# A change to a kernel

A Trainium2 kernel in Tile. Each change is traced through the code before it is run; then its result is given, and at the end why.

## The inputs

From the reference program:

~~~python
D_MODEL = 1024
BATCH = 1
SEQ = 2048
DEPTH = 1
ATTN_HEADS = 8
HEAD_DIM = 64
ATTN_WIDTH = ATTN_HEADS * HEAD_DIM
GMLP_GROUPS = 4
GMLP_GROUP_DIM = 128
GMLP_WIDTH = GMLP_GROUPS * GMLP_GROUP_DIM
MIX_WIDTH = ATTN_WIDTH + GMLP_WIDTH
IN_WIDTH = 3 * ATTN_WIDTH + 2 * GMLP_WIDTH
CHUNK = 128
WINDOW_DILATIONS = ((128, 1), (512, 4), (2048, 16))
BLOCK = 128
D_FF = 4 * D_MODEL
EPS = 1e-6
kernel_name = "hybrid_dilated_attn_gmlp_block"
_first_inputs = setup_inputs
_narrow_inputs = setup_inputs
_drawn_inputs = setup_inputs
def setup_inputs(seed: int = 0) -> dict:
    key = jax.random.key(seed)
    ks = jax.random.split(key, 16)
    f32 = jnp.float32
    def nrm(k, shape, scale):
        return jax.random.normal(k, shape, f32) * scale
    L = DEPTH
    return {
        "x": jax.random.normal(ks[0], (BATCH, SEQ, D_MODEL), f32),
        "norm1_g": 1.0 + nrm(ks[1], (L, D_MODEL), 0.02),
        "w_in": nrm(ks[2], (L, D_MODEL, IN_WIDTH), D_MODEL ** -0.5),
        "q_norm_g": 1.0 + nrm(ks[3], (L, HEAD_DIM), 0.02),
        "k_norm_g": 1.0 + nrm(ks[4], (L, HEAD_DIM), 0.02),
        "ln_v_g": 1.0 + nrm(ks[5], (L, GMLP_GROUPS, GMLP_GROUP_DIM), 0.02),
        "ln_v_b": nrm(ks[6], (L, GMLP_GROUPS, GMLP_GROUP_DIM), 0.02),
        "w_spatial": nrm(ks[7], (L, GMLP_GROUPS, CHUNK, CHUNK), CHUNK ** -0.5),
        "b_spatial": 1.0 + nrm(ks[8], (L, GMLP_GROUPS, CHUNK), 0.1),
        "attn_out_g": 1.0 + nrm(ks[9], (L, ATTN_WIDTH), 0.02),
        "gmlp_out_g": 1.0 + nrm(ks[10], (L, GMLP_WIDTH), 0.02),
        "w_out": nrm(ks[11], (L, MIX_WIDTH, D_MODEL), MIX_WIDTH ** -0.5),
        "norm2_g": 1.0 + nrm(ks[12], (L, D_MODEL), 0.02),
        "w_ff1": nrm(ks[13], (L, D_MODEL, D_FF), D_MODEL ** -0.5),
        "w_ff2": nrm(ks[14], (L, D_FF, D_MODEL), D_FF ** -0.5),
    }
def setup_inputs(seed=0):
    import zlib
    import numpy as np
    out = dict(_first_inputs(seed))
    spreads = {}
    factors = {'q_norm_g': 4.551,
     'k_norm_g': 5.818,
     'ln_v_g': 8.0,
     'ln_v_b': 8.0,
     'attn_out_g': 5.419,
     'gmlp_out_g': 5.092,
     'norm2_g': 3.817}
    for name, (base, spread) in spreads.items():
        noise = np.random.default_rng([zlib.crc32(name.encode()), seed]).standard_normal(out[name].shape)
        drawn = base * np.exp(spread * noise) if base else spread * noise
        out[name] = __import__('jax').numpy.asarray(drawn.astype(out[name].dtype))
    for name, factor in factors.items():
        out[name] = (out[name] * factor).astype(out[name].dtype)
    return out
def setup_inputs(seed=0):
    out = dict(_narrow_inputs(seed))
    wider = {'ln_v_g': 4.29, 'ln_v_b': 4.1, 'b_spatial': 3.53, 'attn_out_g': 3.97, 'gmlp_out_g': 3.99}
    for name, times in wider.items():
        mean = out[name].mean()
        out[name] = (mean + times * (out[name] - mean)).astype(out[name].dtype)
    return out
def setup_inputs(seed=0):
    import zlib
    import numpy as np
    out = dict(_drawn_inputs(seed))
    spreads = {}
    factors = {}
    for name, (base, spread) in spreads.items():
        noise = np.random.default_rng([zlib.crc32(name.encode()), seed]).standard_normal(out[name].shape)
        drawn = base * np.exp(spread * noise) if base else spread * noise
        out[name] = __import__('jax').numpy.asarray(drawn.astype(out[name].dtype))
    for name, factor in factors.items():
        out[name] = (out[name] * factor).astype(out[name].dtype)
    return out
~~~

## The kernel

This version passes the check below. Parts that the changes do not touch are left out, as marked.

~~~python
from contextlib import ExitStack
import concourse.bass as bass
import concourse.tile as tile
from concourse import mybir
from concourse.masks import make_identity
from concourse._compat import with_exitstack
F32 = mybir.dt.float32
F32R = mybir.dt.float32r
AF = mybir.ActivationFunctionType
ALU = mybir.AluOpType
AX = mybir.AxisListType
PSUM = bass.MemoryType.PSUM
DRAM = bass.MemoryType.DRAM
P = 128
S = 2048
D = 1024
H = 8
HD = 64
AW = H * HD
GW = 512
NG = 4
DFF = 4096
EPS = 1e-6
NT = S // P
# ... lines 25 to 35 stand in the diff
GEAT = 13
TML = 3
X0S = (-4, 9, 15, 20)
A0T, RTG = 1, ("m", "a", "rb")
WUL = (-2, -1, 2, 3, 7, 8, 13, 14)
# ... lines 41 to 64 left out
class Halves:
    def __init__(self, *tiles):
        self.tiles = [t.rearrange("p (k t) -> p k t", k=4) for t in tiles]
    def __getitem__(self, at):
        rows, k, cols = at
        if isinstance(k, slice):
            return self.tiles[k.start // 4][rows, :, cols]
        return self.tiles[k // 4][rows, k % 4, cols]
# ... lines 73 to 99 left out
):
# ... lines 101 to 103 left out
    w_in = w_in[0]
    w_out = w_out[0]
    w_ff1 = w_ff1[0]
    w_ff2 = w_ff2[0]
    out = out[0]
# ... lines 109 to 116 stand in the diff
    de_d = dram.tile([H, S], F32, name="de_d")
    ge_d = dram.tile([2, P, GW], F32, name="ge_d")
    at_d = dram.tile([AW, S], F32, name="at_d")
    x1_d = [dram.tile([512, D], F32, name=f"x1_d{b}") for b in range(S // 512)]
    A_OF = {1: ("11", "22", ALU.add), 2: ("21", "22", ALU.add), 3: ("11", None, None), 4: ("22", None, None),
# ... lines 122 to 124 left out
    C_OF = {1: (("11", ALU.add), ("22", ALU.add)), 2: (("21", ALU.add), ("22", ALU.subtract)),
            3: (("12", ALU.add), ("22", ALU.add)), 4: (("11", ALU.add), ("21", ALU.add)),
            5: (("11", ALU.subtract), ("12", ALU.add)), 6: (("22", ALU.add),), 7: (("11", ALU.add),)}
    h_d = [dram.tile([8, P, 4, 512], F32, name=f"h_d{b}") for b in range(2)]
# ... lines 129 to 138 left out
    def few(pool, n, tag, bufs=1, dtype=F32, fill=64):
        return pool.tile([P, fill // bufs], dtype, tag=tag, name=tag, bufs=bufs)[:, :n]
    def split_sb(dst_hi, dst_lo, raw, scale=None, on_pool=False):
        if on_pool and scale is not None:
            en.gpsimd.tensor_scalar(raw, raw, scale, None, ALU.mult)
            scale = None
        if scale is None:
            en.scalar.activation(dst_hi, raw, AF.Copy)
            (en.gpsimd if on_pool else en.vector).tensor_tensor(dst_lo, raw, f32(dst_hi), ALU.subtract)
        else:
            en.scalar.activation(dst_hi, raw, AF.Copy, scale=scale)
            en.vector.scalar_tensor_tensor(dst_lo, raw, scale, f32(dst_hi), ALU.mult, ALU.subtract)
    def split_ps(dst_hi, dst_lo, ps):
        en.scalar.activation(dst_hi, ps, AF.Copy)
        en.vector.tensor_tensor(dst_lo, ps, f32(dst_hi), ALU.subtract)
    def inv_rms(dst, ssq, n):
        en.vector.tensor_scalar(dst, ssq, 1.0 / n, EPS, ALU.mult, ALU.add)
        en.gpsimd.tensor_tensor(dst, dst, expo[: dst.shape[0], : dst.shape[1]], ALU.pow)
    def inv_rms_n(pool, dst, ssq, n, name):
        w = dst.shape[1]
# ... lines 159 to 161 left out
        en.scalar.activation(dst, v, AF.Sqrt)
        en.vector.reciprocal(dst, dst)
        en.vector.tensor_tensor(a, dst, dst, ALU.mult)
        en.vector.scalar_tensor_tensor(a, v, -0.5, a, ALU.mult, ALU.mult)
        en.vector.scalar_tensor_tensor(dst, a, 1.5, dst, ALU.add, ALU.mult)
    def gemm3(ps, pairs, by_pass=False):
        n = len(pairs)
        if by_pass:
            every = [(ah, bh) for ah, _, bh, _ in pairs]
            every += [p for ah, al, bh, bl in pairs for p in ((al, bh), (ah, bl))]
            for i, (a, b) in enumerate(every):
                en.tensor.matmul(ps, a, b, start=(i == 0), stop=(i == 3 * n - 1))
            return
        for i, (ah, al, bh, bl) in enumerate(pairs):
            en.tensor.matmul(ps, ah, bh, start=(i == 0), stop=False)
            en.tensor.matmul(ps, ah, bl, start=False, stop=False)
            en.tensor.matmul(ps, al, bh, start=False, stop=(i == n - 1))
    def load_x(t):
        xt = xrg_pool.tile([P, D], F32, tag="xt", name="xt", bufs=XRB)
        en.sync.dma_start(xt, x[t * P : (t + 1) * P, :])
        return xt
    def load_x_t(pool, pst, t, nxt=2, newton=False, tag="tr", xt=None, apart=False, into=None):
        if xt is None:
            xt = load_x(t)
        if into is None:
            xh = pool.tile([P, KD, P], F32R, tag="xh", name="xh", bufs=nxt)
            xl = pool.tile([P, KD, P], F32R, tag="xl", name="xl", bufs=nxt)
        else:
            xh, xl = into
# ... lines 191 to 200 left out
        transpose_split(pst, xt, xh, xl, tag)
# ... lines 202 to 205 left out
    def transpose_split(pst, src, dh, dl, tag="tr"):
# ... lines 207 to 212 left out
    def turn_h(pst, h, hT):
        hT3 = hT.rearrange("p (k t) -> p k t", k=KD)
        for k0 in (0, 4):
            ks = slice(k0, k0 + 4)
# ... lines 217 to 225 left out
        at = lambda name: half[int(name[0]) - 1, int(name[1]) - 1]
# ... lines 227 to 240 left out
    xrg = tc.tile_pool(name="xrg", bufs=1, side="right", reuse_waits="tile")
# ... lines 242 to 252 left out
    m16f = mk1[:, 0, 0:P].unsqueeze(1).broadcast_to([P, 4, P])
    def masks(m):
# ... lines 255 to 260 left out
        return mk[:, 0:256].unsqueeze(1).broadcast_to([P, 2, 256]), mk
# ... lines 262 to 264 left out
    def sweep1():
        if True:
            st, late = ExitStack(), ExitStack()
            wp = st.enter_context(tc.tile_pool(name="w1p", bufs=1, reuse_waits="tile"))
            xp = st.enter_context(tc.tile_pool(name="x1p", bufs=2, reuse_waits="tile"))
            pst = late.enter_context(tc.tile_pool(name="ps_t1", bufs=2, space=PSUM, side="right", reuse_waits="tile"))
            psm = st.enter_context(tc.tile_pool(name="ps_m1", bufs=4, space=PSUM, reuse_waits="tile"))
            pss = late.enter_context(tc.tile_pool(name="ps_s1", bufs=2, space=PSUM, side="right", reuse_waits="tile"))
            zh, zl = wg_tiles()
            wh = [zh] + [[wp.tile([P, AW], F32R, name=f"wh{c}_{k}") for k in range(KD)] for c in (1, 2)]
            wl = [zl] + [[wp.tile([P, AW], F32R, name=f"wl{c}_{k}") for k in range(KD)] for c in (1, 2)]
            vts = []
            for i in range(2):
                vt = wp.tile([P, H, VW], F32R, name=f"vt{i}")
                nc.gpsimd.memset(f32(vt[:, :, HD : HD + 2]), 1.0)
                vts.append(vt)
            gains = wp.tile([P, 32], F32, name="gains")
            gq, gqk = gains[:, 0:2], gains[:, 2:3]
            for half in range(2):
                rows = slice(half * HD, (half + 1) * HD)
                nc.scalar.dma_start(gq[rows, 0:1], q_norm_g[0].rearrange("(d o) -> d o", o=1))
                nc.scalar.dma_start(gq[rows, 1:2], k_norm_g[0].rearrange("(d o) -> d o", o=1))
            xs = [None] * NT
            en.pinned = PIN1
            xs[0], norm = load_x_t(xp, pst, 0, newton=True, apart=True, xt=x_0)
            with tc.tile_pool(name="stg", bufs=6, reuse_waits="tile") as stg:
                for c in range(3):
                    for k0 in range(0, KD, 2):
                        raw = stg.tile([P, 2, AW], F32, tag="wraw", name="wraw")
                        nc.sync.dma_start(
                            raw, w_in[k0 * P : (k0 + 2) * P, c * AW : (c + 1) * AW].rearrange("(k p) n -> p k n", p=P)
                        )
                        for k in (k0, k0 + 1):
                            split_sb(wh[c][k], wl[c][k], raw[:, k - k0, :], g1[:, k : k + 1], 8 * c + k in WP1)
                    if c == 0:
                        norm()
                        x_1 = load_x(1)
                        en.vector.scalar_tensor_tensor(gqk, gq[:, 0:1], HD ** -0.5, gq[:, 1:2], ALU.mult, ALU.mult)
# ... lines 303 to 305 left out
            sp = late.enter_context(tc.tile_pool(name="s1", bufs=2, side="right", reuse_waits="tile"))
            mrows = {}
            kring = sp.tile([P, NG, 1024], F32R, name="kring", bufs=1)
            def normed(ps, r):
                sq = sp.tile([P, AW], F32, tag="sq", name="sq", bufs=1)
                nc.scalar.activation(sq, ps, AF.Square, scale=r)
                ss = sp.tile([P, 2, H], F32, tag="qss", name="qss", bufs=4)
                nc.vector.tensor_reduce(ss[:, 0, :], sq.rearrange("p (h d) -> p h d", d=HD), axis=AX.X, op=ALU.add)
                inv_rms_n(sp, ss[:, 1, :], ss[:, 0, :], HD, "qnw")
                nc.vector.tensor_scalar(ss[:, 1, :], ss[:, 1, :], r, None, ALU.mult)
                qn = sp.tile([P, AW], F32, tag="qn", name="qn", bufs=2)
                nc.vector.tensor_tensor(
                    qn.rearrange("p (h d) -> p h d", d=HD),
                    ps.rearrange("p (h d) -> p h d", d=HD),
                    ss[:, 1, :].unsqueeze(2).broadcast_to([P, H, HD]),
                    ALU.mult,
                )
                return qn
            def transposed(qn, gain, hi, lo):
                pt = pst.tile([P, 4, P], F32, tag="tr", name="ps_tr")
                for j in range(4):
                    nc.tensor.transpose(pt[:, j, :], qn[:, j * P : (j + 1) * P], ident)
                if gain is None:
                    split_ps(hi, lo, pt)
                else:
# ... lines 331 to 353 stand in the diff
                    ps = pss.tile([P, 2, 256], F32, tag="sc", name="ps_sc")
                    for j, (qv, kv, mk, col) in enumerate(units[i : i + 2]):
                        order[0].matmul(ps[:, j, : mk.shape[1]], qv, kv, start=True, stop=True)
                    for j, (qv, kv, mk, col) in enumerate(units[i : i + 2]):
                        n = mk.shape[1]
                        jk = sp.tile([P, 256], F32, tag="jk", name="jk", bufs=1)
# ... lines 360 to 362 left out
            def max1(t, qhi):
                tg, pos = t % 4, t % 8
                m1 = few(sp, H, "m1", 2)
                units = []
                for h in (0, 2, 1, 3, 4, 6, 5, 7):
                    pr, hh = divmod(h, 2)
                    rows = slice(hh * HD, (hh + 1) * HD)
                    if t == 0:
                        kv, mk = kring[rows, pr, 0:P], mk_own
                    elif pos == 0:
                        kv, mk = kring[rows, pr, :].rearrange("p (b i) -> p b i", i=P)[:, 0::7, :], mk_op
                    else:
                        kv, mk = kring[rows, pr, (pos - 1) * P : (pos + 1) * P], mk_po
                    units.append((qhi[rows, pr, tg * P : (tg + 1) * P], kv, mk, h))
                maxima(m1, units)
                return m1
            def fold1(t, m1):
                pt = pst.tile([P, 4, P], F32, tag="tr", name="ps_tr")
                order[0].transpose(pt[:H, 0, :], m1, ident)
                if t % 4 == 0:
                    mrows[t // 4] = sp.tile([H, 512], F32, tag="mrow", name="mrow")
                order[1].tensor_copy(mrows[t // 4][:, t % 4 * P : (t % 4 + 1) * P], pt[:H, 0, :])
            def max4(G, m4, qhi, heads):
                half = G % 2
                units = []
                for h in heads:
                    pr, hh = divmod(h, 2)
                    rows = slice(hh * HD, (hh + 1) * HD)
                    for r in range(4):
                        if G == 0:
                            kv, mk = kring[rows, pr, r:512:4], mk_own
                        else:
                            kv, mk = kring[rows, pr, r::4], (mk_po if half == 1 else mk_op)
                        units.append((qhi[rows, pr, r::4], kv, mk, r * H + h))
                maxima(m4, units)
            def fold4(G, m4):
                pt = pst.tile([P, 4, P], F32, tag="tr", name="ps_tr")
                for r in range(4):
                    order[0].transpose(pt[:H, r, :], m4[:, r * H : (r + 1) * H], ident)
                mv = mrows[G].rearrange("p (i r) -> p r i", r=4)
                order[1].tensor_tensor(mv, pt[:H], mv, ALU.max)
# ... lines 404 to 410 stand in the diff
                G, tg = divmod(t, 4)
# ... lines 412 to 432 stand in the diff
                    fold1(t, los["m1"])
                    if tg == 3:
                        m4s[G] = sp.tile([P, 4 * H], F32, tag="m4", name="m4")
            def late4(t, n):
                G = t // 4 - 1
                if G < 0 or G not in m4s:
                    return
                tg = t % 4
                max4(G, m4s[G], qhis[G], range(tg * 2, tg * 2 + 2))
# ... lines 442 to 447 stand in the diff
                en.pinned = PINT if t < 1 else ()
                if 0 < t < NT - 1:
                    xs[t + 1] = load_x_t(xp, pst, t + 1, newton=True)
# ... lines 451 to 456 stand in the diff
                        xs[1] = load_x_t(xp, pst, 1, newton=True, xt=x_1)
# ... lines 458 to 472 stand in the diff
                late4(t, 2)
            behind(NT - 1, *last, 0)
# ... lines 475 to 482 stand in the diff
            behind(NT - 1, *last, 2)
            G = NT // 4 - 1
            nc.vector.memset(m4s[G], -3e38)
            def rest(heads):
                max4(G, m4s[G], qhis[G], heads)
                fold4(G, m4s[G])
                store_m(G, heads)
            rest(range(0, 2))
            st.close()
            def finish(pe, dve):
# ... lines 493 to 496 left out
                rest(range(RH, H))
                late.close()
            return finish
    def attention(finish, xnp, xs, tpe, wu):
        with ExitStack() as st:
            tp = st.enter_context(tc.tile_pool(name="a0", bufs=2, reuse_waits="tile"))
            cp = tp
            psm = st.enter_context(tc.tile_pool(name="ps_am", bufs=MXB, space=PSUM, reuse_waits="tile"))
            pe, act, dve, pool, sy = (InOrder(tc, e) for e in (nc.tensor, nc.scalar, nc.vector, nc.gpsimd, nc.sync))
# ... lines 506 to 531 stand in the diff
                        sy.dma_start(f32(V[1]), v_d[h].rearrange("(b i) c -> i b c", i=P))
                    else:
                        V[4] = v_tile(sp, "v4").rearrange("p (b r) c -> p b r c", r=4)
                        sy.dma_start(f32(V[4]), v_d[h].rearrange("(b i r) c -> i b r c", i=P, r=4))
                        V[16] = v_tile(sp, "v16")
                        sy.dma_start(f32(V[16]), v_d[h].rearrange("(i r) c -> i r c", r=16))
                m16 = few(tp, 16, "m16", 2)
                def group(r0, psm=psm, queue=sy):
# ... lines 540 to 546 stand in the diff
                        queue.dma_start(f32(q2[HD : HD + 1, :]), f32(nm))
                    def turn():
                        pe.transpose(ps[:16, 0, :], m16, ident)
                        later.append([0, row])
                    def reduce():
                        for j in range(4):
                            jk = tp.tile([P, P], F32, tag="jka", name="jka")
                            dve.tensor_tensor_reduce(
                                jk, ps[:, j, :], mk_own, 1.0, -3e38, ALU.add, ALU.max, accum_out=m16[:, r0 + j : r0 + j + 1]
                            )
                        if r0 == 12:
# ... lines 558 to 571 stand in the diff
            if X0S is None:
                xs[0] = next(more)(xnp)
            else:
                next(more)
            next(more)
            with tc.tile_pool(name="ps_ax", bufs=3, space=PSUM, reuse_waits="tile") as psx:
                for reduce in [group(r0, psx if r0 else psm, nc.scalar) for r0 in range(0, 16, 4)]:
                    reduce()
                due(True)
                due(True)
            next(more, None)
            sp = st.enter_context(tc.tile_pool(name="a1", bufs=2, reuse_waits="tile"))
            pss = st.enter_context(tc.tile_pool(name="ps_as", bufs=PSB, space=PSUM, reuse_waits="tile"))
            pso = st.enter_context(tc.tile_pool(name="ps_ao", bufs=8 - PSB - MXB, space=PSUM, reuse_waits="tile"))
# ... lines 586 to 594 stand in the diff
                dve.tensor_tensor(pm, pm, msk[:, :n] if len(msk.shape) == 2 else msk, ALU.add)
                ph = sp.tile([P, 512], F32R, tag="ph", name="ph", bufs=PB)
                pl = sp.tile([P, 512], F32R, tag="pl", name="pl", bufs=PB)
                act.activation(ph[:, :n], ps[:, :n], AF.Exp)
                act.activation(e[:, :n], ps[:, :n], AF.Exp)
                def split():
                    if i in LODS:
                        later.append([LOL, lambda: dve.tensor_tensor(pl[:, :n], e[:, :n], f32(ph[:, :n]), ALU.subtract)])
                    else:
                        pool.tensor_tensor(pl[:, :n], e[:, :n], f32(ph[:, :n]), ALU.subtract)
                splits.append(split)
# ... lines 606 to 608 left out
            def pv(o, v, ph, pl, first):
                pe.matmul(o[: HD + 1], v[:, 0 : HD + 1], ph, start=first, stop=False, skip_group_check=True)
                pe.matmul(o[: HD + 1], v[:, 0 : HD + 1], pl, start=False, stop=False, skip_group_check=True)
                pe.matmul(o[:HD], v[:, HD + 2 : VW], ph, start=False, stop=True, skip_group_check=True)
            def evacuate(g, dst, src):
                if g in EVA:
                    act.activation(dst, src, AF.Copy)
                else:
                    dve.tensor_copy(dst, src)
# ... lines 618 to 624 stand in the diff
                by_s = lambda t, s=16: t.rearrange("p (s i) -> p s i", s=s)
                qv, q2v = by_s(qh), by_s(q2)
                def pv1(b0, ph, pl):
                    col = 0
                    for b in (b0, b0 + 1):
# ... lines 630 to 633 left out
                        parts = [(g, 8 * w, slice(0, n if w < 3 else 8))]
                        if w == 3 and b < 15:
                            parts.append((g + 1, 0, slice(8, 16)))
                        for gg, i, cols in parts:
# ... lines 638 to 640 left out
                            o = by_s(banks[gg])[:, :, i : i + cols.stop - cols.start]
                            pv(o, V[1][:, b, :], hi[:, :, cols], lo[:, :, cols], first)
                        if w == 3:
                            later.append([EVL, lambda g=g: evacuate(
                                g, nacc[:, g * 512 : (g + 1) * 512].rearrange("p (i s) -> p s i", s=16), by_s(banks[g])
                            )])
                for b0 in range(0, 16, 2):
                    units = []
# ... lines 649 to 655 stand in the diff
                def pv4(r, c0, ph, pl):
                    if c0 == 0:
                        banks["r"] = new_bank()
                    o = by_s(banks["r"], 4)
                    col = 0
                    for cb in (c0, c0 + 1):
                        n = 64 if cb < 3 else 32
                        cs = slice(col, col + 4 * n)
                        pv(
                            o[:, :, 32 * cb : 32 * cb + n], V[4][:, cb, r, :],
                            by_s(ph[:, cs], 4), by_s(pl[:, cs], 4), cb == 0,
                        )
                        col += 4 * n
                def pv16(r, ph, pl):
                    o = banks["r"]
                    for c in range(4):
                        cs = slice(c * P, (c + 1) * P)
                        pv(o[:, cs], V[16][:, 4 * c + r, :], ph[:, cs], pl[:, cs], False)
                    def finish():
                        dve.tensor_tensor(nv[:, r], by_s(o, 4), nv[:, r], ALU.add)
                        if r == 3:
# ... lines 677 to 696 stand in the diff
                if step == X0S[0]:
                    ss = few(xnp, 2, "xss", 4)
                    xh = xnp.tile([P, KD, P], F32R, tag="xh", name="xh", bufs=1)
                    xl = xnp.tile([P, KD, P], F32R, tag="xl", name="xl", bufs=1)
                    xt = xrg_pool.tile([P, D], F32, tag="xt", name="xt", bufs=XRB)
                    sy.dma_start(xt, x[0:P, :])
                    xs[0] = xt, xh, xl, ss[:, 1:2]
                    raws["ss"] = ss
                if xs[0] is None:
                    return
                xt, xh, xl, rs = xs[0]
                for n, k0 in enumerate((0, 4)):
                    ks = slice(k0, k0 + 4)
                    if step == X0S[1 + n]:
                        ps = raws["x"] = psm.tile([P, 4, P], F32, tag="mx", name="ps_tr")
                        for k in range(4):
                            pe.transpose(ps[:, k, :], xt[:, (k0 + k) * P : (k0 + k + 1) * P], ident)
                    if step == X0S[1 + n] + 1:
                        act.activation(xh[:, ks, :], raws["x"], AF.Copy)
                    if step == X0S[1 + n] + 2:
                        dve.tensor_tensor(xl[:, ks, :], raws["x"], f32(xh[:, ks, :]), ALU.subtract)
                if step == X0S[3]:
                    xn = xnp.tile([P, D], F32, tag="xn", name="xn", bufs=1)
                    act.activation(xn, xt, AF.Square, accum_out=raws["ss"][:, 0:1])
                if step == X0S[3] + 1:
                    dve.tensor_scalar(rs, raws["ss"][:, 0:1], 1.0 / D, EPS, ALU.mult, ALU.add)
# ... lines 723 to 730 stand in the diff
                    first_x(step)
                for k in range(KD):
                    gain = g1[:, k : k + 1]
                    if step == WUL[k]:
                        raws[k] = xnp.tile([P, 512], F32, tag="wraw", name="wraw", bufs=WRB)
                        sy.dma_start(raws[k], w_in[k * P : (k + 1) * P, 3 * AW : 3 * AW + GW])
                    if step == WUH[k]:
                        act.activation(wu[k], raws[k], AF.Copy, scale=gain)
                    if step == WUH[k] + 1:
# ... lines 740 to 749 stand in the diff
                    if len(pend) > PD:
                        f, a = pend.pop(0)
# ... lines 752 to 757 stand in the diff
                    if h + 1 < H and i0 in MXAT:
                        later.append([0, group(4 * MXAT.index(i0))])
                    weights(len(jobs) * (h - H + 1) + i)
            for split in splits:
                split()
            step = len(jobs)
            for f, a in pend:
                f(*a)
                due()
                weights(step)
                step += 1
            due(True)
    def sweep2(xnp, xs, pst, wu):
        if True:
            st, late = ExitStack(), ExitStack()
            wuh, wul = [wu[:KD], wg["h"]], [wu[KD:], wg["l"]]
            w2p = tc.tile_pool(name="w2p", bufs=1, side="right", reuse_waits="tile")
            wp = w2p.__enter__()
            gp = st.enter_context(tc.tile_pool(name="s2g", bufs=1, reuse_waits="tile"))
            sp = late.enter_context(tc.tile_pool(name="s2", bufs=2, side="right", reuse_waits="tile"))
            psm = late.enter_context(tc.tile_pool(name="ps_m2", bufs=5, space=PSUM, reuse_waits="tile"))
            psr = late.enter_context(tc.tile_pool(name="ps_r2", bufs=1, space=PSUM, reuse_waits="tile"))
            woh, wol = (
                [
                    blocks([wp.tile([P, 2, 512], F32R, tag=f"wo{a}{c}{k}", name=f"wo{a}{c}{k}") for k in range(KD // 2)])
# ... lines 783 to 786 left out
            def load_w(hi, lo, src, gains, share=9):
                for k in range(KD):
                    tag, n = (("m", 2), ("a", 1), ("m", 2), ("rb", 1))[k % 4]
                    raw = sp.tile([P, 512], F32, tag=tag, name="wraw", bufs=n)
                    en.sync.dma_start(raw, src[k * P : (k + 1) * P, :])
                    split_sb(hi[k], lo[k], raw, gains[:, k : k + 1], k % share == share - 1)
            lng = gp.tile([P, GW], F32, name="lng")
            lnb = gp.tile([P, GW], F32, name="lnb")
            wsh = gp.tile([P, NG, P], F32R, name="wsh")
            wsl = gp.tile([P, NG, P], F32R, name="wsl")
            go_b = few(wp, KD + NG, "go")
            go, bsp = go_b[:, :KD], go_b[:, KD:]
            def constants():
                en.scalar.dma_start(lng, ln_v_g.rearrange("o g c -> o (g c)").broadcast_to([P, GW]))
                en.scalar.dma_start(lnb, ln_v_b.rearrange("o g c -> o (g c)").broadcast_to([P, GW]))
# ... lines 802 to 804 left out
                wsr = xnp.tile([P, GW], F32, tag="wraw", name="wsr", bufs=WRB)
                en.scalar.dma_start(wsr.rearrange("t (g s) -> t g s", g=NG), w_spatial[0].rearrange("g t s -> t g s"))
                en.gpsimd.affine_select(
                    wsr.rearrange("t (g s) -> t g s", g=NG), wsr.rearrange("t (g s) -> t g s", g=NG),
                    [[0, NG], [-1, P]], ALU.is_ge, 0.0, base=0, channel_multiplier=1,
                )
                return lambda: transpose_split(pst, wsr, wsh, wsl)
            def gemm_g(t):
                _, xh, xl, r = xs[t]
                if t >= NT - 2:
                    return None
                pg = psm.tile([P, GW], F32, tag="mm", name="ps_mm")
                gemm3(pg, [(xh[:, k, :], xl[:, k, :], wuh[1][k], wul[1][k]) for k in range(KD)])
                return pg
            def mixer(t, pg):
                _, xh, xl, r = xs[t]
                if t < NT - 2:
                    g = gp.tile([P, GW], F32, tag="gg", name="gg")
                else:
                    g = ges[t - NT + 2]
# ... lines 825 to 828 left out
                st6 = few(gp, NG * 6, "st6", 2).rearrange("p (g s) -> p g s", g=NG)
                mv = few(gp, NG * 2, "mv", 2).rearrange("p (g s) -> p g s", g=NG)
                rs = few(gp, NG, "rs", 2)
                vec = InOrder(tc, nc.vector) if LNP <= t else en.vector
                for j in range(NG):
                    vec.bn_stats(st6[:, j, :], g[:, j * P : (j + 1) * P])
                for j in range(NG):
                    vec.bn_aggr(mv[:, j, :], st6[:, j, :])
                inv_rms(rs, mv[:, :, 1], 1)
                for j in range(NG):
# ... lines 839 to 842 left out
                gh = gp.tile([P, GW], F32R, tag="gh", name="gh")
                gl = gp.tile([P, GW], F32R, tag="gl", name="gl")
                split_sb(gh, gl, g, on_pool=PG)
                pu = psm.tile([P, GW], F32, tag="mm", name="ps_mm")
# ... lines 847 to 852 left out
                pz = psm.tile([P, NG, P], F32, tag="mm", name="ps_mm")
# ... lines 854 to 892 left out
            def norm_a(s1):
                pr = psr.tile([P, 1], F32, tag="r", name="ps_r")
# ... lines 895 to 901 left out
                pm = psm.tile([P, 512], F32, tag="mm", name="ps_mm")
# ... lines 903 to 906 left out
                pa = psm.tile([P, 512], F32, tag="mm", name="ps_mm")
# ... lines 908 to 925 left out
                    sums_h(t // 2, hts.pop(t - 1), hts.pop(t), lambda: xnp.tile([P, 512], F32, tag="wraw", name="hsum", bufs=WRB), en.vector)
# ... lines 927 to 933 left out
            for t in range(NT):
# ... lines 935 to 964 left out
                if 0 < t < NT - 1:
                    pg = gemm_g(t + 1)
                    if GEAT <= t < GEAT + 2:
                        ges.append(gp.tile([P, GW], F32, tag="gg", name="ge"))
# ... lines 969 to 978 left out
    def mlp(pst, late, rest, xnp, tpe, wop, close):
# ... lines 980 to 986 left out
        with ExitStack() as st, ExitStack() as f1:
# ... lines 988 to 994 left out
            raws = in_turn(*(lambda t=t: xnp.tile([P, 1024], F32, tag=t, name="raw", bufs=1) for t in ("xh", "xl", "xn")))
            new_op = in_turn(
                *(lambda n=n: wp.tile([P, 2, 4, P], F32R, tag=f"a{n}", name="wop") for n in range(1)),
                *(lambda: xrg_pool.tile([P, 2, 4, P], F32R, tag="xt", name="wop", bufs=XRB) for _ in range(XRB)),
                *(lambda n=n: wop.tile([P, 2, 4, P], F32R, tag=f"wol1{n}", name="wop") for n in range(4)),
            )
            pairs = lambda pool, tags: blocks([pool.tile([P, 2, 512], F32R, tag=t, name="hop") for t in tags])
# ... lines 1002 to 1033 left out
            def t_raws(i, half, tiles):
                for c in range(half * NH, (half + 1) * NH, 2):
                    parts = []
                    for at in B_OF[i][:2]:
                        if at is not None:
                            fh, dh = nb(at)
                            r = next(tiles)
                            src = w_ff2[2 * c * P : (2 * c + 4) * P, dh * 512 : (dh + 1) * 512]
# ... lines 1042 to 1062 left out
                    r = xnp.tile([P, 4, P], F32, tag="wraw", name="as", bufs=WRB)
# ... lines 1064 to 1086 left out
            def ff1(j, tb, wops):
# ... lines 1088 to 1134 left out
                for i in (1, 2, 6, 7):
                    first, second, op = A_OF[i]
                    dst = c_tile() if i < 3 else f[first]
# ... lines 1138 to 1140 left out
                lambda n=n: wgp_pool.tile([P, 2, 512], F32, tag=f"zh{n}", name="raw") for n in range(4)
# ... lines 1142 to 1161 left out
            def both(pool, tag, shape, **kw):
                t = pool.tile([P, 2] + shape[1:], F32R, tag=tag, name="split", **kw)
                return [t[:, 0], t[:, 1]]
# ... lines 1165 to 1193 left out
            last = {at: max(ORDER2.index(i) for i in C_OF if any(c == at for c, _ in C_OF[i])) for at in ("11", "12", "21", "22")}
            def ff2(i, half, n, ts, s):
# ... lines 1196 to 1202 left out
                for at, op in C_OF[i]:
                    th, dh = nb(at)
                    gt = 2 * n + th
                    if gt not in accs:
                        accs[gt] = wop.tile([P, D], F32, tag=next(places), name=f"acc{gt}")
# ... lines 1208 to 1228 left out
    xnp_ = tc.tile_pool(name="xnp", bufs=1, reuse_waits="tile")
    xnp = xnp_.__enter__()
    xs, wu = [None] * NT, []
    tpe_ = tc.tile_pool(name="a0e", bufs=1, reuse_waits="tile")
    tpe = tpe_.__enter__()
# ... lines 1234 to 1248 left out
def kernel(**inputs):
# ... lines 1250 to 1256 left out
    for name in _INS:
        a = _np.ascontiguousarray(inputs[name])
        arrays[f"in_{name}_dram"] = a
        args.append(nc.dram_tensor(f"in_{name}_dram", a.shape, _mybir.dt.from_np(a.dtype), kind="ExternalInput").ap())
    for i, (shape, dtype) in enumerate(_OUTS):
        dt = _mybir.dt.from_np(_np.dtype(dtype))
        args.append(nc.dram_tensor(f"out_{i}_dram", shape, dt, kind="ExternalOutput").ap())
# ... lines 1264 to 1268 left out
~~~

## The check

Each version is built for the chip and then run in the instruction-level simulator with its race detector on. The run must end, and the outputs must be finite and agree with the reference within bounds. A version can fail by a data race, a semaphore race, a deadlock, NaN or inf, wrong values, a read of memory that it has not written, or a refusal by the build. The simulator fills memory that was never written with NaN and refuses most reads of bytes that still belong to an earlier tile. Tile gives a tile its slot at its first write; tiles of one tag take their slots in the order in which the code first writes them, while other ready work may be reordered; a deadlock over slots is found when the kernel is built.

## Change 1, to the kernel above

~~~diff
--- before.py
+++ after.py
@@ -25,11 +25,11 @@
 KD = D // P
 VW = 2 * HD + 2
 NEG = -30000.0
-PD, PB, EB, LOL, EVL = 4, 5, 4, 2, 1
+PD, PB, EB, LOL, EVL = 4, 5, 3, 1, 1
 LODS = (9, 19)
 EVA = (0, 1, 2, 3)
-MXAT = (5, 8, 11, 14)
-V1AT, V4AT = 12, 4
+MXAT = (6, 9, 11, 13)
+V1AT, V4AT, K1AT = 12, 4, 9
 XRB = 3
 X0AT = 0
 WRB, WPS = 2, 9
@@ -109,8 +109,7 @@
     f32 = lambda t: t.bitcast(F32)
     const = ctx.enter_context(tc.tile_pool(name="const", bufs=1))
     dram = ctx.enter_context(tc.tile_pool(name="dram", bufs=1, space=DRAM))
-    qt_d = dram.tile([H, P, S], F32, name="qt_d")
-    kt_d = dram.tile([H, P, S], F32, name="kt_d")
+    qt_d, kt_d, k4_d, k16_d = (dram.tile([NG, 2, P, S], F32, name=f"{n}_d") for n in ("qt", "kt", "k4", "k16"))
     v_d = dram.tile([H, S, VW], F32, name="v_d")
     mx_d = dram.tile([H, S], F32, name="mx_d")
     rd_d = dram.tile([H, S], F32, name="rd_d")
@@ -331,23 +330,27 @@
                     nc.scalar.activation(hi, pt, AF.Copy, scale=gain)
                     nc.vector.scalar_tensor_tensor(lo, pt, gain, f32(hi), ALU.mult, ALU.subtract)
             def store_t(dst, part, src, toks):
-                for hh in range(2):
-                    nc.sync.dma_start(
-                        dst[hh::2, part * HD : (part + 1) * HD, toks].rearrange("h d t -> d h t"),
-                        f32(src[hh * HD : (hh + 1) * HD]),
-                    )
-            def store_q(G):
-                for pr in range(NG):
-                    for part, src in ((0, f32(qhis[G])), (1, qlos[G])):
-                        qp = sp.tile([P, 16, 32], F32, tag="qp", name="qp", bufs=2)
-                        nc.gpsimd.tensor_copy(qp, src[:, pr, :].rearrange("p (i s) -> p s i", s=16))
-                        for hh in range(2):
-                            nc.sync.dma_start(
-                                qt_d[2 * pr + hh, part * HD : (part + 1) * HD, :].rearrange("d (s i) -> d s i", s=16)[
-                                    :, :, G * 32 : (G + 1) * 32
-                                ],
-                                qp[hh * HD : (hh + 1) * HD],
-                            )
+                nc.sync.dma_start(dst[:, part, :, toks].rearrange("g p t -> p g t"), f32(src))
+            def store_by(dst, m, G, pr, part, src):
+                end = G == NT // 4 - 1
+                n = 512 // m
+                tag = "qn" if part == 0 and end else "qp"
+                qp = sp.tile([P, AW], F32, tag=tag, name="qp", bufs=2).rearrange("p (s i) -> p s i", s=m)
+                src = f32(src).rearrange("p (i s) -> p s i", s=m)
+                if part == 0:
+                    nc.scalar.activation(qp, src, AF.Copy)
+                else:
+                    nc.gpsimd.tensor_copy(qp, src)
+                queue = nc.scalar if part == 1 and end else nc.sync
+                queue.dma_start(dst[pr, part].rearrange("p (s i) -> p s i", s=m)[:, :, G * n : (G + 1) * n], qp)
+            def store_g(G, prs):
+                cols = slice((G % 2) * 512, (G % 2 + 1) * 512)
+                for pr in prs:
+                    for part, k, q in ((0, kring[:, pr, cols], qhis[G][:, pr, :]), (1, klos[G][:, pr, :], qlos[G][:, pr, :])):
+                        store_by(qt_d, 16, G, pr, part, q)
+                        store_by(k16_d, 16, G, pr, part, k)
+                    store_by(k4_d, 4, G, pr, 0, kring[:, pr, cols])
+                    store_by(k4_d, 4, G, pr, 1, klos[G][:, pr, :])
             order = [nc.tensor, nc.vector]
             def maxima(m, units):
                 for i in range(0, len(units), 2):
@@ -404,7 +407,7 @@
             def store_m(G, heads):
                 rows = slice(heads[0], heads[-1] + 1)
                 nc.scalar.dma_start(mx_d[rows, G * 512 : (G + 1) * 512], mrows[G][rows, :])
-            qhis, qlos = {}, {}
+            qhis, qlos, klos = {}, {}, {}
             los = {}
             m4s = {}
             def behind(t, qn, kn, step):
@@ -412,21 +415,22 @@
                 if step == 0:
                     if tg == 0:
                         qhis[G] = sp.tile([P, NG, 512], F32R, tag="qhi", name="qhi")
-                        qlos[G] = sp.tile([P, NG, 512], F32, tag="qlo", name="qlo", bufs=1)
-                    los["k"] = sp.tile([P, NG, P], F32R, tag="klo", name="klo")
+                        qlos[G] = sp.tile([P, NG, 512], F32R, tag="qlo", name="qlo", bufs=1)
+                        klos[G] = sp.tile([P, NG, 512], F32R, tag="klo", name="klo", bufs=1)
                     pos = t % 8
                     toks = slice(t * P, (t + 1) * P)
                     cols = slice(tg * P, (tg + 1) * P)
                     transposed(qn, gqk, qhis[G][:, :, cols], qlos[G][:, :, cols])
-                    transposed(kn, None, kring[:, :, pos * P : (pos + 1) * P], los["k"])
-                    store_t(kt_d, 1, los["k"], toks)
+                    transposed(kn, None, kring[:, :, pos * P : (pos + 1) * P], klos[G][:, :, cols])
                     if G == NT // 4 - 1:
                         store_t(kt_d, 0, kring[:, :, pos * P : (pos + 1) * P], toks)
+                        store_t(kt_d, 1, klos[G][:, :, cols], toks)
                     elif tg == 3:
                         gt = slice(G * 512, (G + 1) * 512)
                         store_t(kt_d, 0, kring[:, :, (G % 2) * 512 : (G % 2 + 1) * 512], gt)
+                        store_t(kt_d, 1, klos[G], gt)
                     if tg == 3:
-                        store_q(G)
+                        store_g(G, range(NG))
                 elif step == 1:
                     los["m1"] = max1(t, qhis[G])
                 else:
@@ -442,6 +446,10 @@
                 if tg == 3:
                     fold4(G, m4s.pop(G))
                     store_m(G, range(H))
+            def keep_v(t, ps, r):
+                vt = vts[t % 2]
+                split_sb(vt[:, :, 0:HD], vt[:, :, HD + 2 : VW], ps.rearrange("p (h d) -> p h d", d=HD), r)
+                nc.sync.dma_start(v_d[:, t * P : (t + 1) * P, :].rearrange("h t c -> t h c"), f32(vt))
             last = None
             gsrc = w_in[:, 3 * AW + GW : 3 * AW + 2 * GW]
             for t in range(NT):
@@ -451,6 +459,9 @@
                 _, xh, xl, r = xs[t]
                 ns = []
                 for c in range(3):
+                    if c == 2 and t >= NT - 2:
+                        behind(t - 1, *last, c)
+                        continue
                     ps = psm.tile([P, AW], F32, tag="mm", name="ps_mm")
                     gemm3(ps, [(xh[:, k, :], xl[:, k, :], wh[c][k], wl[c][k]) for k in range(KD)], (t, c) in BYP)
                     if (t, c) == (0, X1AT):
@@ -458,15 +469,13 @@
                     if c < 2:
                         ns.append(normed(ps, r))
                     else:
-                        vt = vts[t % 2]
-                        split_sb(vt[:, :, 0:HD], vt[:, :, HD + 2 : VW], ps.rearrange("p (h d) -> p h d", d=HD), r)
-                        nc.sync.dma_start(v_d[:, t * P : (t + 1) * P, :].rearrange("h t c -> t h c"), f32(vt))
+                        keep_v(t, ps, r)
                     if last is not None:
                         behind(t - 1, *last, c)
                     if t == NT - 1 and c == 0:
                         wg["h"], wg["l"] = wg_tiles()
                         for k in range(KD):
-                            raw = sp.tile([P, AW], F32, tag="graw", name="graw", bufs=2)
+                            raw = sp.tile([P, AW], F32, tag="qp", name="graw", bufs=2)
                             nc.sync.dma_start(raw, gsrc[k * P : (k + 1) * P, :])
                             split_sb(wg["h"][k], wg["l"][k], raw, g1[:, k : k + 1])
                 last = ns
@@ -475,8 +484,13 @@
             for t in (NT - 2, NT - 1):
                 _, xh, xl, r = xs[t]
                 ps = psm.tile([P, AW], F32, tag="mm", name="ps_mm")
+                gemm3(ps, [(xh[:, k, :], xl[:, k, :], wh[2][k], wl[2][k]) for k in range(KD)])
+                keep_v(t, ps, r)
+            for t in (NT - 2, NT - 1):
+                _, xh, xl, r = xs[t]
+                ps = psm.tile([P, AW], F32, tag="mm", name="ps_mm")
                 gemm3(ps, [(xh[:, k, :], xl[:, k, :], wg["h"][k], wg["l"][k]) for k in range(KD)])
-                ge = sp.tile([P, GW], F32, tag="graw", name="ge")
+                ge = sp.tile([P, GW], F32, tag="qp", name="ge", bufs=2)
                 nc.scalar.activation(ge, ps, AF.Copy, scale=r)
                 nc.scalar.dma_start(ge_d[t - NT + 2], ge)
             behind(NT - 1, *last, 1)
@@ -506,26 +520,30 @@
             def v_tile(pool, tag):
                 t = pool.tile([P, 16 * VW + 32], F32R, tag=tag, name=tag, bufs=1)
                 return t[:, : 16 * VW].rearrange("p (b c) -> p b c", c=VW)
-            k2s = []
+            k2 = tpe.tile([P, S], F32R, tag="k2", name="k2", bufs=1)[: HD + 1]
+            nc.gpsimd.memset(f32(k2[HD : HD + 1, :]), 1.0)
+            ones = tp.tile([P, P], F32R, tag="ones", name="ones", bufs=1)[HD : HD + 1]
+            nc.gpsimd.memset(f32(ones), 1.0)
             def prepare(h):
+                pr, rows = h // 2, slice(h % 2 * HD, (h % 2 + 1) * HD)
                 kq = tp if h % 2 else tpe
-                ks = kq.tile([P, S], F32R, tag="ks", name="ks", bufs=1)
+                k16 = kq.tile([P, S], F32R, tag="ks", name="k16", bufs=1)
                 qh = kq.tile([P, S], F32R, tag="qh", name="qh", bufs=1)
                 q2 = kq.tile([P, S], F32R, tag="q2", name="q2", bufs=1)[: HD + 1]
-                if h < 2:
-                    k2s.append(kq.tile([P, S], F32R, tag="k2", name="k2", bufs=1)[: HD + 1])
-                    nc.gpsimd.memset(f32(k2s[h][HD : HD + 1, :]), 1.0)
-                k2 = k2s[h % 2]
-                sy.dma_start(f32(qh[0:HD, :]), qt_d[h, 0:HD, :])
-                sy.dma_start(f32(ks[0:HD, :]), kt_d[h, 0:HD, :])
-                sy.dma_start(f32(ks[HD:P, :]), kt_d[h, HD:P, :])
-                sy.dma_start(f32(q2[0:HD, :]), qt_d[h, HD:P, :])
-                sy.dma_start(f32(qh[HD:P, :]), qt_d[h, 0:HD, :])
-                sy.dma_start(f32(k2[0:HD, :]), kt_d[h, 0:HD, :])
+                both = lambda t: t[pr, :, rows, :]
+                sy.dma_start(f32(k16), both(k16_d))
+                sy.dma_start(f32(qh), qt_d[pr, 0:1, rows, :].broadcast_to([2, HD, S]))
+                sy.dma_start(f32(q2[0:HD, :]), qt_d[pr, 1, rows, :])
                 m14 = few(tp, 16, "m14", 2)
                 nc.scalar.dma_start(m14, mx_d[h].rearrange("(i r) -> i r", r=16))
                 V = {}
-                T = [ks, qh, k2, q2, V]
+                T = [qh, q2, k16, V]
+                def load_k(m):
+                    k = (tp if m == 1 else sp).tile([P, S], F32R, tag=f"k{m}", name=f"k{m}", bufs=1)
+                    T.append(k)
+                    sy.dma_start(f32(k), both(kt_d if m == 1 else k4_d))
+                    if m == 1:
+                        sy.dma_start(f32(k2[0:HD, :]), kt_d[pr, 0, rows, :])
                 def load_v(part):
                     if part == 1:
                         V[1] = v_tile(tp, "v1")
@@ -540,7 +558,7 @@
                     ps = psm.tile([P, 4, P], F32, tag="mx", name="ps_mx")
                     for j in range(4):
                         s = r0 + j
-                        pe.matmul(ps[:, j, :], qh[0:HD, s * P : (s + 1) * P], ks[0:HD, s::16], start=True, stop=True)
+                        pe.matmul(ps[:, j, :], qh[0:HD, s * P : (s + 1) * P], k16[0:HD, s * P : (s + 1) * P], start=True, stop=True)
                     def row():
                         nm = tp.tile([P, P], F32R, tag="nm", name="nm", bufs=1)[:16]
                         dve.tensor_scalar(nm, ps[:16, 0, :], -1.0, None, ALU.mult)
@@ -558,14 +576,15 @@
                             dve.tensor_tensor(m16, m16, m14, ALU.max)
                             later.append([0, turn])
                     return reduce
-                return T, group, load_v
+                return T, group, load_v, load_k
             later, splits = [], []
             def due(everything=False):
                 now = [x for x in later if everything or x[0] <= 0]
                 later[:] = [[n - 1, f] for n, f in later if not (everything or n <= 0)]
                 for _, f in now:
                     f()
-            T, group, load_v = prepare(0)
+            T, group, load_v, load_k = prepare(0)
+            load_k(1)
             load_v(1)
             act.activation(root, ones_c, AF.Exp)
             more = finish(pe, dve)
@@ -586,9 +605,9 @@
             def scores(units, msk, i):
                 ps = pss.tile([P, 512], F32, tag="sc", name="ps_as")
                 n = 0
-                for ks, k2, qh, q2, w in units:
-                    pe.matmul(ps[:, n : n + w], ks, qh, start=True, stop=False)
-                    pe.matmul(ps[:, n : n + w], k2, q2, start=False, stop=True)
+                for pairs, w in units:
+                    for j, (k, q) in enumerate(pairs):
+                        pe.matmul(ps[:, n : n + w], k, q, start=j == 0, stop=j == len(pairs) - 1)
                     n += w
                 e = sp.tile([P, 512], F32, tag="e", name="e", bufs=EB)
                 pm = ps[:, :n] if len(msk.shape) == 2 else ps.rearrange("p (a i) -> p a i", a=msk.shape[1])
@@ -618,7 +637,7 @@
             def new_bank():
                 return pso.tile([HD + 1, 512], F32, tag="o", name="ps_o")
             def head_jobs(h, T):
-                ks, qh, k2, q2, V = T
+                qh, q2, k16, V, ks, k4 = T
                 nacc = sp.tile([HD + 1, S], F32, tag="nacc", name="nacc")
                 jobs = []
                 banks = {}
@@ -649,7 +668,7 @@
                     for b in (b0, b0 + 1):
                         n = 16 if b < 15 else 8
                         kk, qq = slice(b * P, (b + 1) * P), slice(8 * b, 8 * b + n)
-                        units.append((ks[:, kk], k2[:, kk], qv[:, :, qq], q2v[:, :, qq], 16 * n))
+                        units.append((((ks[:, kk], qv[:, :, qq]), (k2[:, kk], q2v[:, :, qq])), 16 * n))
                     jobs.append((units, m16t if b0 < 14 else m16e, lambda ph, pl, b0=b0: pv1(b0, ph, pl)))
                 qv, q2v = (t.rearrange("p (c r i) -> p r c i", c=4, r=4) for t in (qh, q2))
                 nv = nacc.rearrange("p (i c r) -> p r c i", c=4, r=4)
@@ -677,20 +696,21 @@
                             sy.dma_start(de_d[h : h + 1, :], nacc[HD : HD + 1, :])
                             sy.dma_start(at_d[h * HD : (h + 1) * HD, :], nacc[:HD, :])
                     later.append([EVL, finish])
+                def three(k, q, q2):
+                    return (ones, q2[HD : HD + 1]), (k, q), (k[0:HD], q2[0:HD])
                 for r in range(4):
                     for c0 in (0, 2):
                         units = []
                         for cb in (c0, c0 + 1):
                             n = 64 if cb < 3 else 32
-                            s0 = r + cb * 512
-                            kk, qq = slice(s0, s0 + 509, 4), slice(32 * cb, 32 * cb + n)
-                            units.append((ks[:, kk], k2[:, kk], qv[:, r, :, qq], q2v[:, r, :, qq], 4 * n))
+                            kk, qq = slice(512 * r + cb * P, 512 * r + (cb + 1) * P), slice(32 * cb, 32 * cb + n)
+                            units.append((three(k4[:, kk], qv[:, r, :, qq], q2v[:, r, :, qq]), 4 * n))
                         jobs.append((units, m4t if c0 == 0 else m4e, lambda ph, pl, r=r, c0=c0: pv4(r, c0, ph, pl)))
                     units = []
                     for c in range(4):
                         s = 4 * c + r
-                        kk, qq = slice(s, None, 16), slice(s * P, (s + 1) * P)
-                        units.append((ks[:, kk], k2[:, kk], qh[:, qq], q2[:, qq], P))
+                        kk = slice(s * P, (s + 1) * P)
+                        units.append((three(k16[:, kk], qh[:, kk], q2[:, kk]), P))
                     jobs.append((units, m16f, lambda ph, pl, r=r: pv16(r, ph, pl)))
                 return jobs
             def first_x(step):
@@ -723,8 +743,8 @@
                     pool.tensor_tensor(rs, rs, expo[:, 0:1], ALU.pow)
             raws = {}
             def weights(step):
-                if step == 0:
-                    for tag in ("ks", "qh", "q2", "k2"):
+                if step in (0, 8):
+                    for tag in ("qh", "ks", "q2") if step == 0 else ("k2",):
                         w = tpe.tile([P, 4, GW], F32R, tag=tag, name="wu", bufs=1)
                         wu.extend(w[:, k, :] for k in range(4))
                 if X0S is not None:
@@ -740,10 +760,11 @@
                         dve.scalar_tensor_tensor(wu[KD + k], raws[k], gain, f32(wu[k]), ALU.mult, ALU.subtract)
             pend = []
             for h in range(H):
+                load_k(4)
                 jobs = head_jobs(h, T)
                 load_now = load_v
                 if h + 1 < H:
-                    T, group, load_v = prepare(h + 1)
+                    T, group, load_v, load_k = prepare(h + 1)
                 for i, (units, msk, fin) in enumerate(jobs):
                     pend.append((fin, scores(units, msk, i)))
                     due()
@@ -752,6 +773,8 @@
                         f(*a)
                     if i == V4AT:
                         load_now(4)
+                    if h + 1 < H and i == K1AT:
+                        load_k(1)
                     if h + 1 < H and i == V1AT:
                         load_v(1)
                     i0 = i - HS0 if h == 0 else i
~~~

### Trace

1. Hunks in order.
   - Constants: `EB` 4→3, `LOL` 2→1, new `MXAT`, new `K1AT`.
   - DRAM: `qt_d, kt_d, k4_d, k16_d` as [NG,2,P,S].
   - `store_t`, `store_by` and `store_g` replace the old stores; tags `qp` and `qn`.
   - `klos[G]` is [P,4,512] with bufs=1; `qlos` becomes F32R.
   - `keep_v`; V of t=14,15 moves after the loop; `graw` and `ge` use tag `qp`.
   - Attention: one `k2`, a `ones` row, `k16` under tag `ks`, `load_k(1)` under tag `k1` in `tp`, `load_k(4)` under tag `k4` in `sp`.
   - `scores` takes lists of pairs; `head_jobs` unpacks six; `three` gives three matmuls.
   - `weights` allocates `k2` at step 8.

2. DRAM layouts. `store_by(k16_d, 16, ...)` reads token 16i+s and writes column s*128+G*32+i. Group 0 fills i=0..31 of each s, group 3 fills i=96..127. The read `k16[:, s*P:(s+1)*P]` is therefore tokens s::16, as before. For m=4, n=128 and the column is s*512+G*128+i. The read `512 * r + cb * P` gives tokens r+4(128cb+j) = r+512cb+4j, the old slice `s0, s0 + 509, 4`. For r=3, cb=3 it ends at 2048. These agree.

3. Partitions. `both` takes `t[pr, :, rows, :]`, shape [2,64,S]: part 0 (hi) fills rows 0-63 and part 1 (lo) rows 64-127. `qh` gets qhi twice by the broadcast. `k[0:HD]` is then k hi and `q2[0:HD]` is q lo. The sum is ones·(-max) + khi·qhi + klo·qhi + khi·qlo, which matches the old pair. The DMA pairs a [128,S] destination with a [2,64,S] source; element counts agree at 128*2048. Whether the builder demands equal rank is not shown, and the Trainium skill does not say. The partition-step hazard concerns the SBUF side, and here the extra dimension is in DRAM only.

4. Are all DRAM parts written? `kt_d` for G=0..2 is stored at tg=3 for both parts, and for G=3 per tile with `store_t(kt_d, 1, klos[G][:, :, cols], toks)`. `qt_d`, `k16_d` and `k4_d` are written for pr 0..3, parts 0 and 1, G 0..3. `v_d` rows for t=14,15 are written by the second `keep_v` loop before `st.close()`. The weights `wh[2]` and the `vts` belong to `wp`, still open there. Nothing is missing.

5. Slots in sweep 1. At t=12, `klos[3]` needs the slot of `klos[2]`, whose readers (`store_t`, `store_g`) were traced at behind(11,0). At the end, part 0 uses tag `qn`: in behind(15,0) both `transposed` calls come before `store_g`, so kn's last reader precedes the new writers. `qp` runs in writing order: graw ×8 at t=15, then the final stores, then ge ×2; each earlier tile's reader is traced before its successor's successor. Space: klo goes from 2×2 KiB to 8 KiB, and the two graw buffers of 2 KiB go away, so no growth.

6. Skipped V at t=14,15: `behind(t - 1, *last, c)` then `continue` still runs step 2, which is fold1 and at tg=3 the m4 tile. t=14 gives behind(13,2) and t=15 gives behind(14,2). No step is lost.

7. `T` order. For head 0, `prepare(0)` then `load_k(1)` appends ks, and the loop's `load_k(4)` appends k4: six items in the order `qh, q2, k16, V, ks, k4`. `sp` is evaluated only for m=4, after it is bound. For h+1, `load_k(1)` runs at i=9 and `load_k(4)` at the next head's top, before `head_jobs`. The rebinding by `prepare(h + 1)` comes after `load_k(4)`. The order holds.

8. Shared `k2` and `k1`. Their readers are jobs 0..7 only, and dilated jobs use `k4`, `k16` and `ones`. The reload at i=9 is traced after `scores` of job 9, beyond those readers, so Tile gives the WAR wait. Row 64 of `k2` is memset once and no reload touches it. `k4` is reloaded at the head's top, after job 19's scores of the previous head.

9. `weights`. wu is qh (k 0..3), ks (4..7), q2 (lo 0..3), and k2 (lo 4..7) from step 8. Is `wu[KD+4]` indexed before then? `WUL[4]` is 7, so its cast is at 7 or later and the lo write at `WUH+1` ≥ 8, after the extension at the top of the same call. `WUH` itself is left out. Head 7 sits in `tp`, so the tpe tags qh/ks/q2 are head 6's and done. k2's last reader is job 7 of head 7, before step 8. `wu[:KD]` is still the hi half.

10. `EB=3` with in-order engines. Does `e` of job 12 need a release traced later? Job 9 is in `LODS`. If its split is run at `scores(10)` (those lines are left out), it is appended with 1, falls to 0 in `due()` after scores(10), and runs after scores(11), before e of job 12. `PD=4`: job 9 is popped at i=13, after pl is written.

11. `MXAT` (6,9,11,13): the last group is traced at i=13 (+HS0 for head 0). Its reduce, turn and row take a few `due` calls and land before the next head's job 0, since 20 jobs leave six trips. q2 row 64 and the -max are thus written before `scores` reads them. The `m14` load comes from prepare.

12. The new `ones` matmul: `(ones, q2[HD : HD + 1])` is K=1 at partition 64, lhsT [1,128], legal as a row position. `start` falls on it and it covers all columns of the unit. The next unit's `start` clears only bits in the bank, and the first unit is already complete, so data stays.

13. Row tiles. The order on PE is K=1 at row 64, K=128, K=64 at row 0, then the next unit's K=1 at row 64 in the same bank. The Trainium skill's PSUM page reports a collision for writes from different row tiles of one tiling mode. Here K=64 takes a 64-row tile and K=1 a 32-row tile, so by size the modes differ; inside a unit the K=128 matmul separates them. The skill does not state the case of two modes, and Tile gives only queue order. `max1` pairs heads 0,2 then 1,3 so that one bank sees one row tile, which shows the rule matters here. This stays open.

14. Space in attention: tp swaps k2 for k1 and adds 0.5 KiB of ones; sp adds 8 KiB of k4 and loses 2 KiB of e. Growth is 6.5 KiB, and the total cannot be formed from the printed lines.

15. Weighing. No certain fault was found. The open points are the K=64/K=1 neighbours in one bank (a B), then the space or DMA rank (an H). The riskiest new access is the reload of the single `k2` while head h is running, closed by `i == K1AT` with K1AT=9 beyond jobs 0..7. The forecast is a pass, with a bank conflict as the main alternative.

Verdict before the run: it passes the check (chance of passing: 68 in 100).

### Result

The version passed the check.

## Why change 1 passed

A near version deadlocked:

~~~text
DeadlockException: Deadlock detected!
Tile xt_9030 (needed by I-9031, InstDMACopy from kernel.py::180) is waiting for a slot of tag 'xt' (without tag= or offset=, a tile's tag is its name) of pool 'xrg' (bufs=3); all of that tag's slots are held by xt_7820, xt_8535, xt_8805.
Tile wraw_8249 (needed by I-8250, InstDMACopy from kernel.py::63) is waiting for a slot of tag 'wraw' (without tag= or offset=, a tile's tag is its name) of pool 'xnp' (bufs=2); all of that tag's slots are held by wraw_8094, wraw_8116.
Tile wu_7930 (needed by I-8219, InstTensorScalarPtr from kernel.py::63) is waiting for a slot of tag 'k2' of pool 'a0e' (bufs=1); all of that tag's slots are held by k2_3985.
[cut]
~~~

From that version to this one:

~~~diff
--- before.py
+++ after.py
@@ -523,4 +523,6 @@
             k2 = tpe.tile([P, S], F32R, tag="k2", name="k2", bufs=1)[: HD + 1]
             nc.gpsimd.memset(f32(k2[HD : HD + 1, :]), 1.0)
+            ones = tp.tile([P, P], F32R, tag="ones", name="ones", bufs=1)[HD : HD + 1]
+            nc.gpsimd.memset(f32(ones), 1.0)
             def prepare(h):
                 pr, rows = h // 2, slice(h % 2 * HD, (h % 2 + 1) * HD)
@@ -637,5 +639,4 @@
             def head_jobs(h, T):
                 qh, q2, k16, V, ks, k4 = T
-                ones = k2[HD : HD + 1, 0:P]
                 nacc = sp.tile([HD + 1, S], F32, tag="nacc", name="nacc")
                 jobs = []
@@ -743,6 +744,6 @@
             raws = {}
             def weights(step):
-                if step == 0:
-                    for tag in ("qh", "ks", "q2", "k2"):
+                if step in (0, 8):
+                    for tag in ("qh", "ks", "q2") if step == 0 else ("k2",):
                         w = tpe.tile([P, 4, GW], F32R, tag=tag, name="wu", bufs=1)
                         wu.extend(w[:, k, :] for k in range(4))
~~~

The tightest place is the handover of tag `k2` in `a0e` (bufs=1) to the weight tile during head 7. The last readers of `k2` are the eight dilation-1 jobs, 0 to 7. The twelve dilated jobs, 8 to 19, read `k4`, `k16` and the separate tile `ones` from `tp`. So `k2` is free before the first low-part write into its successor, at `WUH[k] + 1`.

In the near version `ones = k2[HD : HD + 1, 0:P]` went through `three` into every dilated job, which kept `k2_3985` in use until job 19 of head 7. The message shows `wu_7930` waiting for that slot, needed by I-8219, an `InstTensorScalarPtr`, which fits the write into `wu[KD + k]`. `dve` is `InOrder`, so later mask additions of head 7 queue behind that write. Likely the later scores, which still read `ones`, then could not proceed, and the cycle closed. The `xt` and `wraw` waits are likely consequences.

The deciding rule, from the message and the stated slot rule: a one-slot tag is handed over only after all readers of the old tile, and those readers must not depend on the new tile's write. The `tile()` call also moved from step 0 to step 8, after job 7's scores; neither edit was run alone.

The trace in hindsight. Steps 8 and 9 decided it: "dilated jobs use `k4`, `k16` and `ones`" and "k2's last reader is job 7 of head 7, before step 8". Recounted: 8 + 12 = 20 jobs, `WUL[4]` is 7, and the growth of 8 + 0.5 - 2 = 6.5 KiB holds. The trace did not spell out that `ones` living inside `k2` would break the handover. Step 9 rested on the left-out `WUH`, step 10 on the left-out place of the splits, step 11 on `HS0`. The result settles the DMA rank of step 3 and the space of step 14 for the build. The row-tile question of step 13 stays open for the chip.

To carry over. When a small constant is carved out of a one-slot tile whose tag is later reused, list every reader of the constant and check that none depends, through an in-order engine, on the write of the tag's next tile.
